# A change to a kernel

A Trainium2 kernel in raw Bass. Each change is traced through the code before it is run; then its result is given, and at the end why.

## The inputs

From the reference program:

~~~python
D_MODEL = 1024
BATCH = 1
SEQ = 512
DEPTH = 2
BLOCK = 128
EPS = 1e-6
HEAD_DIM = 64
SB_HEADS = 8
SW_HEADS = 8
SW_KV_HEADS = 2
SW_GROUP = SW_HEADS // SW_KV_HEADS
WINDOW = 128
SB_WIDTH = SB_HEADS * HEAD_DIM
SW_Q_WIDTH = SW_HEADS * HEAD_DIM
SW_KV_WIDTH = SW_KV_HEADS * HEAD_DIM
EVEN_SPLITS = [SB_WIDTH, SB_WIDTH, SB_WIDTH, SW_Q_WIDTH, SW_KV_WIDTH, SW_KV_WIDTH]
EVEN_IN_WIDTH = sum(EVEN_SPLITS)
EVEN_OUT_WIDTH = SB_WIDTH + SW_Q_WIDTH
REL_BUCKETS = 32
REL_MAX_DIST = 128
MLA_HEADS = 16
MLA_NOPE_DIM = 64
MLA_ROPE_DIM = 32
MLA_V_DIM = 64
MLA_Q_RANK = 384
MLA_KV_RANK = 256
MLA_DOWN_WIDTH = MLA_Q_RANK + MLA_KV_RANK + MLA_ROPE_DIM
ROPE_THETA = 10000.0
FFN_HIDDEN = -(-8 * D_MODEL // (3 * 256)) * 256
N_EVEN = (DEPTH + 1) // 2
N_ODD = DEPTH // 2
F32 = jnp.float32
DEPTH_2 = 1
MIX_DIM = D_MODEL
RWKV_HEADS = 8
RWKV_HEAD_DIM = 64
RWKV_DIM = RWKV_HEADS * RWKV_HEAD_DIM
LORA_W = 64
LORA_A = 64
LORA_G = 128
DIFF_HEADS = 4
DIFF_HEAD_DIM = 64
Q_BLOCK = 128
def setup_inputs(seed=0):
    out = dict(first_inputs(seed))
    for name, value in second_inputs(seed + 1).items():
        if name != "x":
            out[name + "_2"] = value
    return out
def setup_inputs(seed=0):
    import zlib
    import numpy as np
    out = dict(_drawn_inputs(seed))
    spreads = {}
    factors = {'even_sinks': 2.958,
     'mla_q_norm': 8.0,
     'mla_kv_norm': 7.014,
     'k_k_2': 8.0,
     'ln_x_b_2': 5.959,
     'lambda_q1_2': 4.301,
     'lambda_k1_2': 4.157,
     'lambda_q2_2': 5.789,
     'conv_b_2': 3.486}
    for name, (base, spread) in spreads.items():
        noise = np.random.default_rng([zlib.crc32(name.encode()), seed]).standard_normal(out[name].shape)
        drawn = base * np.exp(spread * noise) if base else spread * noise
        out[name] = __import__('jax').numpy.asarray(drawn.astype(out[name].dtype))
    for name, factor in factors.items():
        out[name] = (out[name] * factor).astype(out[name].dtype)
    return out
~~~

## The kernel

This version passes the check below. Parts that the changes do not touch are left out, as marked.

~~~python
from contextlib import ExitStack
import math
import numpy as np
import concourse.bass as bass
from concourse import mybir
F32 = mybir.dt.float32
F32R = mybir.dt.float32r
BF16 = mybir.dt.bfloat16
I32 = mybir.dt.int32
ACT = mybir.ActivationFunctionType
ALU = mybir.AluOpType
AX = mybir.AxisListType
P = 128
SEQ = 512
D = 1024
# ... lines 16 to 24 left out
CH = 64
NCH = SEQ // CH
LAM_INIT = 0.8 - 0.6
BL = 32
UW = 2048
CONST_COLS = {}
def constants():
# ... lines 32 to 34 left out
    def put(name, a):
        full = np.zeros((P, a.shape[1]), np.float32)
        full[: a.shape[0]] = a
        at = sum(c.shape[1] for c in cols)
# ... lines 39 to 82 left out
VECTORS = [("attn_norm", 16), ("ffn_norm", 16), ("final_norm", 8), ("ln_attn_pre_2", 8), ("ln_attn_post_2", 8),
# ... lines 84 to 87 left out
def units_of(stages, d):
    units = []
    def rows(w, k0, kt, n0, n):
        return w[k0 * P:(k0 + kt) * P, n0:n0 + n].rearrange("(t p) n -> p t n", p=P)
# ... lines 92 to 126 left out
    first = {}
    for n, (name, _) in enumerate(units):
# ... lines 129 to 137 left out
def build(nc, d, out, scratch, stages):
    units, first = units_of(stages, d)
# ... lines 140 to 155 left out
    with ExitStack() as ctx:
# ... lines 157 to 160 left out
        banks = ctx.enter_context(nc.psum_tensor("banks", [P, 8 * 512], F32))
        bank = [banks[:, 512 * i:512 * (i + 1)] for i in range(8)]
        nconst = d["const_cols"].shape[1]
        con = sb("con", [P, nconst])
# ... lines 165 to 171 left out
        with nc.sbuf_tensor("under_split", [P, 2 * KT * SEQ], F32) as under_split:
            pass
        XH = sb("XH", [P, KT, SEQ], F32R)
        XL = sb("XL", [P, KT, SEQ], F32R)
        w_raw = sb("w_raw", [P, 2, UW])
        w_hi = sb("w_hi", [P, 2, UW], F32R)
        w_lo = sb("w_lo", [P, 2, UW], F32R)
        ARENA = 101 * 256
        with nc.sbuf_tensor("under_arena", [P, ARENA], F32R) as under_arena:
            pass
        arena = sb("arena", [P, ARENA])
        def C(name):
            at, n = CONST_COLS[name]
            return con[:, at:at + n]
        ident = C("ident")
        taken = [0]
        def region(n, *shape):
            a = arena[:, taken[0]:taken[0] + n]
            taken[0] += n
            assert taken[0] <= ARENA, taken[0] * 4
            if len(shape) == 2:
                return a.rearrange("p (a b) -> p a b", b=shape[1])
            if len(shape) == 3:
                return a.rearrange("p (a b c) -> p a b c", b=shape[1], c=shape[2])
            if len(shape) == 4:
                return a.rearrange("p (a b c e) -> p a b c e", b=shape[1], c=shape[2], e=shape[3])
            return a
# ... lines 199 to 204 left out
        w_loaded = [sem("w_loaded0"), sem("w_loaded1")]
        w_hi_ready = sem("w_hi_ready")
# ... lines 207 to 277 left out
        ot_turned = sem("ot_turned")
        ot_hi = sem("ot_hi")
        ot_lo = sem("ot_lo")
# ... lines 281 to 348 left out
        gn_gate = sem("gn_gate")
# ... lines 350 to 352 left out
        taken[0] = 0
        NS = region(1024, 2, 512)
        NTMP = region(1024, 2, 512)
# ... lines 356 to 359 left out
        taken[0] = base0
        xtok = region(4096, ST, D)
        vrow = region(3 * P, 3, P)
        taken[0] = base0
# ... lines 364 to 386 left out
        QL_AT = [sb_at + 1280 + 512 * t for t in range(3)] + [1280]
        SBL_AT = [sb_at + 3072 + 1280 * i for i in range(3)] + [otok_at]
        def sb_tile(n, lower=False):
            at = (qa_at, ka_at)[n // 4] + 512 * (n % 4)
            if lower:
                at = QL_AT[n] if n < 4 else base0 + 512 * (n - 4)
# ... lines 393 to 399 left out
        taken[0] = base0
# ... lines 401 to 411 left out
        early_hi, early_lo = (under_arena[:, at:at + 1024].rearrange("p (a b) -> p a b", b=512) for at in early_at)
        taken[0] = base1
# ... lines 414 to 416 left out
        latent_at = taken[0]
        region(ST * D)
        PTm = arena[:, latent_at:latent_at + 4 * 512].rearrange("p (a b) -> p a b", b=512)
        pair_hi, pair_lo = (under_arena[:, latent_at + 2048 + 512 * i:latent_at + 2560 + 512 * i] for i in range(2))
# ... lines 421 to 425 left out
        assert taken[0] == early_at[1]
        taken[0] = base1
# ... lines 428 to 432 left out
        lora1 = region(SEQ)
        decay = region(4 * 4 * NCH, 4, 4, NCH)
        base2 = taken[0]
        qd = region(8 * SEQ, 8, SEQ)
        kd = region(8 * SEQ, 8, SEQ)
        vd = [NTMP[:, 0, :]] + [region(512) for _ in range(3)]
        taken[0] -= 3 * 512
# ... lines 440 to 446 left out
        wup = NTMP
        resets = NS[:, 0, :]
        taken[0] = base0
# ... lines 450 to 452 left out
        raw_a, raw_b = (w_raw[:, (first["mix_out"] + i) % 2, :] for i in range(2))
# ... lines 454 to 457 left out
        Xc = XTs
        otok_d = under_split[:, 6144:8192].rearrange("p (b a d) -> p a b d", b=4, a=4)
        outer = NS.rearrange("p a b -> p (a b)")
        taken[0] = base2
        KV = region(512, 2, 4, CH)
        KKtok = region(512, 2, 4, CH)
# ... lines 464 to 473 stand in the diff
        Aq = region(NCH * 4 * BL, NCH * 4, BL)
        VAtok = region(1024, 2, 2, 4, CH)
        taken[0] = base0
        Xi = region(1024, 2, 512)
        XiT = region(1024, 2, 512)
        sinks = small[:, 0:8]
# ... lines 480 to 484 left out
        wneg, wsum, wrinv = (small[:, at:at + 8].rearrange("p (a k) -> p a k", k=2) for at in (90, 106, 188))
# ... lines 486 to 506 left out
        def rwkv_tile(j):
            if j >= 12:
                return (lora0, lora1)[j - 12]
            return (rr, kk, vv)[j // 4][:, j % 4, :]
        c0 = vcol["conv_w_2"]
        def V3(i, c, tap, half):
            at = c0 + 44 * tap + 22 * half + c
            return vec[:, bass.ds(i * 2 + at, 1)]
        def VB(i, c, half):
            at = vcol["conv_b_2"] + 22 * half + c
            return vec[:, bass.ds(i * 2 + at, 1)]
        OT_TILES = {"even": 4, "mla": 8, "mix2": 4}
        OT_AT = {"even": 4, "mla": 0, "mix2": 4}
# ... lines 520 to 522 left out
        for half in range(2):
            ATT[f"mla{half}"] = dict(g0=24 * half, list=[(2 * p + e, i, tiles) for p in range(4)
                                                         for i, tiles in enumerate(causal_groups()) for e in range(2)])
# ... lines 526 to 530 left out
        ot_base = {}
# ... lines 532 to 615 left out
        read_of = units_read()
# ... lines 617 to 654 left out
        def compact(b, at=0):
            return pairs(bank[b][:, at:at + 4 * CH])
        def two_banks(b, at=0):
# ... lines 658 to 674 left out
        VAR, GATE = (4, 5), (6, 7)
# ... lines 676 to 679 left out
        EVEN_OUT = ((0, 7), (2, 2), (1, 7), (3, 2))
# ... lines 681 to 684 left out
        SBOFF = {0: 0, 1: 512, 3: 896, 2: 1024}
# ... lines 686 to 692 left out
        def _(sp):
            sp.dma_start(con[:, 0:2 * P], d["const_cols"][:, 0:2 * P]).then_inc(setup_loaded, 16)
            sp.dma_start(vrow[:, :, :], d["vec_rows"].rearrange("(a p) n -> p a n", p=P)).then_inc(setup_loaded, 16)
            def load(slot, src):
                kt, n = src.shape[1], src.shape[2]
                dst = w_raw[:, slot, 0:kt * n].rearrange("p (t n) -> p t n", n=n)
                sp.dma_start(dst, src).then_inc(w_loaded[slot], 16)
# ... lines 700 to 736 left out
            def half_unit(half):
                rows = slice(KT // 2 * half, KT // 2 * (half + 1))
# ... lines 739 to 743 left out
            sp.dma_start(*half_unit(1)).then_inc(w_loaded[0], 16)
# ... lines 745 to 747 left out
            sp.dma_start(con[:, 2 * P:nconst], d["const_cols"][:, 2 * P:nconst]).then_inc(consts_loaded, 16)
            u = 2
            while u < NU:
                stage = units[u][0]
                if stage.endswith("_up"):
                    gate, up, _ = ffn_weights(stage[:4])
# ... lines 754 to 771 left out
                else:
# ... lines 773 to 775 left out
                    if u == first["mix_out"] + 1:
                        sp.wait_ge(rw_t, NCH)
                    load_plain(u)
                    u += 1
            for t in range(ST):
                rows = slice(P * t, P * (t + 1))
                for n in range(2):
# ... lines 783 to 787 left out
                    sp.dma_start(out[0][rows, cols], fin[:, t, cols]).then_inc(stored, 16)
            sp.wait_ge(stored, 16 * 2 * ST)
        @block.gpsimd
        def _(pool):
# ... lines 792 to 822 left out
            for s in stages:
# ... lines 824 to 830 left out
                if s == "ffn2":
                    sum_squares("post")
                    at = vcol["ln_ffn_post_2"]
# ... lines 834 to 845 left out
                if s == "mix2":
# ... lines 847 to 853 left out
                    pool.dma_start(wup[0:64, 0, :], d["w_decay_up_2"][0]).then_inc(wup_loaded, 16)
                    pool.dma_start(wup[64:128, 0, :], d["w_iclr_up_2"][0]).then_inc(wup_loaded, 16)
                    pool.dma_start(wup[:, 1, :], d["w_gate_up_2"][0]).then_inc(wup_loaded, 16)
# ... lines 857 to 863 left out
                    pool.wait_ge(w_lo_ready, first["mix_out"])
# ... lines 865 to 867 left out
                    pool.wait_ge(*read_of[first["mix_out"] - 1])
# ... lines 869 to 911 left out
        def _(act):
# ... lines 913 to 919 left out
            def split(u):
                if u >= NU:
                    return
                act.wait_ge(w_loaded[u % 2], 16 * (u // 2 + 1))
                if u >= 2:
                    act.wait_ge(*read_of[u - 2])
                for to, frm in split_pieces(u, w_raw, w_hi):
                    last = act.activation(to, frm, ACT.Copy)
                last.then_inc(w_hi_ready, 1)
# ... lines 929 to 953 left out
            def turned_kept(k):
                act.wait_ge(turned, 10 + k + 1)
                act.activation(X[:, k, :], bank[TURN_BANK[k]][:, :], ACT.Copy).then_inc(turned_out, 1)
            def own_split(u):
                act.wait_ge(w_loaded[u % 2], 16 * (u // 2 + 1))
                act.wait_ge(gn_out, 4)
                act.wait_ge(rw_yc, NCH)
                act.activation(own_hi, w_raw[:, u % 2, :], ACT.Copy).then_inc(w_hi_ready, 1)
# ... lines 962 to 965 left out
            def attention(name, between=lambda n: None):
                A = ATT[name]
                groups, g0, h0 = A["list"], A["g0"], A["h0"]
                def evacuate(n):
                    g = g0 + n
                    h, gi, tiles = groups[n]
                    lo, hi = tiles[0][3], tiles[-1][3] + P * tiles[-1][2]
# ... lines 973 to 975 left out
                    act.activation(PTb[:, g % 2, lo:hi], bank[3 + g % 2][:, lo:hi], ACT.Copy).then_inc(at_pt, 1)
# ... lines 977 to 994 left out
            def latent_attention(half):
                A = ATT[f"mla{half}"]
                groups, g0 = A["list"], A["g0"]
                def evacuate(n):
                    g = g0 + n
                    h, gi, tiles = groups[n]
                    lo, hi = tiles[0][3], tiles[-1][3] + P * tiles[-1][2]
# ... lines 1002 to 1004 left out
                    act.activation(PTm[:, g % 4, lo:hi], bank[3 + g % 2][:, lo:hi], ACT.Copy).then_inc(at_pt, 1)
                def pair_high(p):
                    act.wait_ge(at_o, g0 + 6 * p + 6)
                    pp = 4 * half + p
                    act.activation(latent_pair(pp)[0], bank[5 + pp % 2][:, :], ACT.Copy).then_inc(ot_hi, 1)
# ... lines 1010 to 1027 left out
            def banded_attention():
                def evacuate(n):
# ... lines 1030 to 1033 left out
                    act.activation(PTw[:, n % 4, 0:2 * P * tiles], bank[n % 2][:, 0:2 * P * tiles],
                                   ACT.Copy).then_inc(wn_pt, 1)
# ... lines 1036 to 1054 left out
            def even_out_high(m):
                t, at = EVEN_OUT[m]
                act.wait_ge(wn_o, 8 if m < 2 else 16)
                act.activation(XH[:, 4 + t, :], bank[at][:, :], ACT.Copy).then_inc(ot_hi, 1)
# ... lines 1059 to 1068 left out
            def query_key_high(n):
                act.wait_ge(lin_free, lin_base["even"] + n + 1)
                act.activation(under_arena[:, sb_tile(n)], arena[:, sb_tile(n, True)], ACT.Copy).then_inc(sb_round, 1)
# ... lines 1072 to 1093 left out
            def out_pair(t):
                act.wait_ge(sb_o, 2 * t + 2)
                if t == 3:
                    act.wait_ge(*read_of[first["even_out"] - 1])
                act.activation(sb_out(t)[0], bank[SBOUT][:, :], ACT.Copy).then_inc(sb_ohi, 1)
# ... lines 1099 to 1113 left out
            def even():
                high("even", 0)
                act.wait_ge(w_first, 16)
                act.activation(w_hi[:, 0, 0:1024], w_raw[:, 0, 0:1024], ACT.Copy).then_inc(w_hi_ready, 1)
                for k in range(1, 4):
                    high("even", k)
                act.wait_ge(w_loaded[0], 16)
                act.activation(w_hi[:, 0, 1024:2048], w_raw[:, 0, 1024:2048], ACT.Copy).then_inc(w_hi_ready, 1)
# ... lines 1122 to 1142 left out
            def ffn_hidden_split(s, u0, j):
                for c in range(2):
                    k = 2 * j + c
                    to = XH[:, k % 4, :] if j else early_hi[:, c, :]
                    act.activation(to, hid[:, k, :], ACT.Copy).then_inc(hs_hi, 1)
            def ffn(s):
# ... lines 1149 to 1151 left out
                def up_high(i, last=False):
                    act.wait_ge(w_loaded[(u0 + 1) % 2], i * 16 + 16 * ((u0 + 1) // 2 + 1))
                    if isinstance(i, int) and not last:
                        act.wait_ge(*read_of[u0 - 1])
                    else:
                        act.wait_ge(u_ready, i * 2 + h0)
                    act.activation(w_hi[:, (u0 + 1) % 2, :], w_raw[:, (u0 + 1) % 2, :], ACT.Copy).then_inc(w_hi_ready, 1)
                def body(i):
# ... lines 1160 to 1171 left out
                    else:
                        act.wait_ge(w_loaded[u0 % 2], i * 16 + 16 * (u0 // 2 + 2))
                        act.wait_ge(g_ready, i * 2 + (h0 + 2))
                        act.activation(w_hi[:, u0 % 2, :], w_raw[:, u0 % 2, :], ACT.Copy).then_inc(w_hi_ready, 1)
# ... lines 1176 to 1204 left out
                with act.Fori(0, 4) as i:
                    for c in range(2):
                        slot = (u0 + c) % 2
                        act.wait_ge(w_loaded[slot], i * 16 + 16 * ((u0 + 2 + c) // 2 + 1))
                        act.wait_ge(w_used, i * 2 + (used_base[s] + 1 + c))
                        act.activation(w_hi[:, slot, :], w_raw[:, slot, :], ACT.Copy).then_inc(w_hi_ready, 1)
                        for e in range(2):
                            act.activation(XH[:, 2 * c + e:2 * c + e + 1, :],
                                           hid[:, bass.ds(i * 4 + (4 + 2 * c + e), 1), :], ACT.Copy).then_inc(hs_hi, 1)
# ... lines 1214 to 1233 left out
            def mla():
# ... lines 1235 to 1247 left out
                for k in range(3):
                    act.wait_ge(xh_free, xh_freed["mla"] + k + 1)
                    act.activation(XH[:, k, :], cq[:, k, :], ACT.Copy, scale=gain_of("q", k)).then_inc(norm_hi, 1)
                reciprocal_root("q", to=rstd1)
                L += 6
                for half in range(2):
                    for u in tok_units(f"mla_q{half}"):
                        split(u + 1)
                        for t in range(4):
                            h = 4 * (u - first[f"mla_q{half}"]) + t
                            act.wait_ge(lin_ready, L + h + 1)
                            act.activation(qc[0:64, h, :], bank[(L + h) % 4][0:64, :], ACT.Copy).then_inc(lin_act, 1)
# ... lines 1260 to 1262 left out
                        if half == 0 and u == first["mla_q0"]:
                            for i in range(2):
                                act.wait_ge(kv_normed, i + 1)
                                act.wait_ge(xh_free, xh_freed["mla"] + 3 + i + 1)
                                act.activation(XH[:, 3 + i, :], cq[:, 3 + i, :], ACT.Copy).then_inc(norm_hi, 1)
                    L += 8
                    for u in tok_units(f"mla_kv{half}"):
                        split(u + 1)
                        for t in range(4):
                            act.wait_ge(lin_ready, L + t + 1)
                            act.activation(kc[0:64, 2 * t, :], bank[(L + t) % 4][0:64, :], ACT.Copy).then_inc(lin_act, 1)
                    if half == 0:
                        act.wait_ge(krope_ready, 1)
                        act.activation(kc[64:128, :, :], krope[64:128, :].unsqueeze(1).broadcast_to([64, 8, SEQ]),
                                       ACT.Copy).then_inc(krope_spread, 1)
# ... lines 1278 to 1280 left out
            def mix2():
# ... lines 1282 to 1304 left out
                act.activation(lora1, lora1, ACT.Sigmoid).then_inc(rw_lora, 1)
# ... lines 1306 to 1334 left out
                act.activation(fac[:, :, 0:NCH - 1], facl[:, :, 0:NCH - 1], ACT.Exp, scale=-DS)
                act.wait_ge(rw_rk, 4)
                attention("diff")
                def inner_rows(first, last):
                    for h in range(2):
                        m = act.activation(Aq[quarter(2 * h), 4 * first:4 * last, :],
                                           Ak[quarter(2 * h), 4 * first:4 * last, quarter(1)], ACT.Copy)
# ... lines 1342 to 1344 left out
                inner_rows(1, NCH)
                def off_diagonal(c):
# ... lines 1347 to 1349 left out
                    for h in range(2):
                        r = quarter(2 * h + 1)
                        m = act.activation(Toff[r, :, :], pairs(off_block(c)[r, :]), ACT.Copy, scale=-1.0)
                    m.then_inc(rw_tl, 1)
                def values_by_token(c):
                    act.wait_ge(rw_turn, 2 * c + 1)
                    if c >= 2:
# ... lines 1357 to 1362 stand in the diff
                def diff_out(t):
                    act.wait_ge(ot_turned, turn_base["mix2"] + t + 1)
                    act.activation(diff_part(XH, t), diff_turned, ACT.Copy, scale=subg).then_inc(ot_hi, 1)
                keys_by_token(0)
                values_by_token(0)
                off_diagonal(0)
                for c in range(NCH):
# ... lines 1370 to 1372 left out
                    act.activation(by_pair(Pn), two_banks(0), ACT.Copy, scale=-1.0).then_inc(rw_pc, 1)
                    if 1 <= c <= 4:
                        diff_out(c - 1)
                    act.wait_ge(rw_u, c + 1)
                    if c >= 1:
                        act.wait_ge(rw_y, c)
                    act.activation(U, compact(1, 4 * CH), ACT.Copy).then_inc(rw_uc, 1)
                    if c == 0:
# ... lines 1381 to 1392 stand in the diff
                    act.activation(NS[:, t % 2, :], vv[:, t, :], ACT.Square).then_inc(gn_sq, 1)
                def group_rstd(t):
                    act.wait_ge(gn_var, t + 1)
                    if t >= 2:
                        act.wait_ge(gn_out, t - 1)
                    link(act.activation(XiT[:, t % 2, :], bank[VAR[t % 2]][:, :], ACT.Ln, scale=1.0 / 64,
                                        bias=epsb[:, 3:4]))
                    act.activation(XiT[:, t % 2, :], XiT[:, t % 2, :], ACT.Exp, scale=-0.5).then_inc(gn_rstd, 1)
                def group_high(t):
                    act.wait_ge(gn_out, t + 1)
                    act.activation(XH[:, t, :], Xi[:, t % 2, :], ACT.Copy).then_inc(gn_hi, 1)
                act.wait_ge(rw_yc, NCH)
# ... lines 1405 to 1413 left out
                for u in tok_units("mix_out"):
                    split(u + 1)
                    for t in range(2):
                        mean_square("post", 2 * (u - first["mix_out"]) + t)
                        if t == 0 and u == tok_units("mix_out")[-1]:
# ... lines 1419 to 1423 left out
            for s in stages:
                {"even": even, "mla": mla, "mix2": mix2}.get(s, lambda: ffn(s))()
        @block.vector
        def _(dve):
# ... lines 1428 to 1432 left out
            def split(u):
                if u >= NU:
                    return
                dve.wait_ge(w_hi_ready, units_split(u + 1))
                for (to, frm), (hi, _) in zip(split_pieces(u, w_raw, w_lo), split_pieces(u, w_raw, w_hi)):
                    last = dve.tensor_tensor(to, frm, hi.bitcast(F32), ALU.subtract)
                last.then_inc(w_lo_ready, 1)
            def low(name, p):
                k = tile_at(name, p)
                dve.wait_ge(norm_hi, split_base[name] + p + 1)
                dve.scalar_tensor_tensor(XL[:, k, :], X[:, k, :], gain_of(name, k), XH[:, k, :].bitcast(F32),
                                         ALU.mult, ALU.subtract).then_inc(norm_lo, 1)
# ... lines 1445 to 1503 left out
            def banded_attention():
                def maxima(n):
                    pair, i, tiles, _ = banded_keys(n)
# ... lines 1507 to 1531 left out
            def even_out_low(m):
                t, at = EVEN_OUT[m]
                dve.wait_ge(ot_hi, ot_base["even"] + m + 1)
                dve.tensor_tensor(XL[:, 4 + t, :], bank[at][:, :], XH[:, 4 + t, :].bitcast(F32),
                                  ALU.subtract).then_inc(ot_lo, 1)
# ... lines 1537 to 1542 left out
            def two_parts(h, piece):
# ... lines 1544 to 1546 left out
                at, to = sp_high[h % 2] + lo, SBL_AT[h % 4] + lo
                link(dve.tensor_copy(under_arena[:, at:at + n], SBL[h % 4][:, lo:lo + n]))
                dve.tensor_tensor(under_arena[:, to:to + n], SBL[h % 4][:, lo:lo + n],
                                  under_arena[:, at:at + n].bitcast(F32), ALU.subtract).then_inc(sb_sp, 1)
            def query_key_low(n):
                dve.wait_ge(sb_round, n + 1)
                dve.tensor_tensor(under_arena[:, sb_tile(n, True)], arena[:, sb_tile(n, True)], under_arena[:, sb_tile(n)].bitcast(F32),
                                  ALU.subtract).then_inc(sb_rest, 1)
            def out_pair_low(t):
                dve.wait_ge(sb_ohi, t + 1)
                hi, lo = sb_out(t)
                dve.tensor_tensor(lo, bank[SBOUT][:, :], hi.bitcast(F32), ALU.subtract).then_inc(sb_olo, 1)
# ... lines 1559 to 1579 left out
            def even():
                for f in range(KT):
# ... lines 1582 to 1585 left out
                    if f == 1:
                        dve.wait_ge(w_hi_ready, 1)
# ... lines 1588 to 1590 left out
                    if f == 4:
                        dve.wait_ge(w_hi_ready, 2)
# ... lines 1593 to 1595 left out
                for u in tok_units("even_qkv"):
# ... lines 1597 to 1632 left out
                    if j == 0:
# ... lines 1634 to 1641 left out
                        at = vcol["final_norm"]
                        dve.tensor_scalar(gain1c, vec[:, at:at + KT], 1.0 / 32, None, ALU.mult)
                        at2 = vcol["ln_attn_pre_2"]
                        dve.tensor_tensor(gain12, vec[:, at:at + KT], vec[:, at2:at2 + KT], ALU.mult).then_inc(gains_ready, 1)
# ... lines 1646 to 1694 left out
            def hidden_split(j):
                for c in range(2):
                    k = 2 * j + c
                    hi, to = (XH[:, k % 4, :], XL[:, k % 4, :]) if j else (early_hi[:, c, :], early_lo[:, c, :])
                    dve.wait_ge(hs_hi, hs_count[0] + 1)
                    dve.tensor_tensor(to, hid[:, k, :], hi.bitcast(F32), ALU.subtract).then_inc(hs_lo, 1)
                    hs_count[0] += 1
            hs_count = [0]
            def ffn(s):
# ... lines 1704 to 1706 left out
                def up_low(i):
                    dve.wait_ge(w_hi_ready, units_split(i * 2 + (u0 + 2)))
                    a = (u0 + 1) % 2
                    dve.tensor_tensor(w_lo[:, a, :], w_raw[:, a, :], w_hi[:, a, :].bitcast(F32),
                                      ALU.subtract).then_inc(w_lo_ready, 1)
                def up_low_next(i):
                    dve.wait_ge(w_hi_ready, units_split(i * 2 + (u0 + 3)))
                    a = u0 % 2
                    dve.tensor_tensor(w_lo[:, a, :], w_raw[:, a, :], w_hi[:, a, :].bitcast(F32),
                                      ALU.subtract).then_inc(w_lo_ready, 1)
# ... lines 1717 to 1769 left out
                with dve.Fori(0, 4) as i:
                    for c in range(2):
                        slot = (u0 + c) % 2
                        dve.wait_ge(w_hi_ready, units_split(i * 2 + (u0 + 3 + c)))
                        dve.tensor_tensor(w_lo[:, slot, :], w_raw[:, slot, :], w_hi[:, slot, :].bitcast(F32),
                                          ALU.subtract).then_inc(w_lo_ready, 1)
                        for e in range(2):
                            j = 2 * c + e
                            dve.wait_ge(hs_hi, i * 4 + (hs0 + j + 1))
                            dve.tensor_tensor(XL[:, j:j + 1, :], hid[:, bass.ds(i * 4 + (4 + j), 1), :],
                                              XH[:, j:j + 1, :].bitcast(F32), ALU.subtract).then_inc(hs_lo, 1)
# ... lines 1781 to 1870 left out
            def latent_attention(half):
# ... lines 1872 to 1893 left out
                def pair_low(p):
                    pp = 4 * half + p
                    hi, lo = latent_pair(pp)
                    dve.wait_ge(ot_hi, ot_base["mla"] + pp + 1)
                    dve.tensor_tensor(lo, bank[5 + pp % 2][:, :], hi.bitcast(F32), ALU.subtract).then_inc(ot_lo, 1)
# ... lines 1899 to 1906 left out
            def mla():
# ... lines 1908 to 1937 left out
                for half in range(2):
                    for u in tok_units(f"mla_q{half}"):
# ... lines 1940 to 1952 left out
                        if half == 0 and u == first["mla_q0"]:
                            for n in range(2):
                                dve.wait_ge(norm_hi, split_base["kv"] + n + 1)
                                dve.tensor_tensor(XL[:, 3 + n, :], cq[:, 3 + n, :], XH[:, 3 + n, :].bitcast(F32),
                                                  ALU.subtract).then_inc(norm_lo, 1)
# ... lines 1958 to 1974 left out
            def mix2():
# ... lines 1976 to 2019 left out
                def value(j):
                    at = 256 * (j // 4)
# ... lines 2022 to 2069 left out
            def own_split(u):
                dve.wait_ge(w_hi_ready, units_split(u + 1))
                dve.tensor_tensor(own_lo, w_raw[:, u % 2, :], own_hi.bitcast(F32), ALU.subtract).then_inc(w_lo_ready, 1)
# ... lines 2073 to 2086 left out
            def decays(t):
# ... lines 2088 to 2096 left out
                dve.tensor_tensor(RT[:, 0, :], RT[:, 4, :], sgw[:, t, :], ALU.subtract).then_inc(rw_d, 1)
# ... lines 2098 to 2110 left out
            def rwkv_chunks(difference, squared, square_sum):
# ... lines 2112 to 2129 left out
                def diff_low(t):
                    dve.wait_ge(ot_turned, turn_base["mix2"] + t + 1)
                    dve.wait_ge(ot_hi, ot_base["mix2"] + t + 1)
                    dve.scalar_tensor_tensor(diff_part(XL, t), diff_turned, subg, diff_part(XH, t).bitcast(F32),
                                             ALU.mult, ALU.subtract).then_inc(ot_lo, 1)
# ... lines 2135 to 2149 left out
                for c in range(NCH):
                    if c >= 1:
                        added(c - 1)
                    if c + 1 < NCH:
# ... lines 2154 to 2161 left out
                        if c == 0:
                            dve.tensor_tensor(by_pair(new), two_banks(2), by_pair(rate), ALU.mult).then_inc(rw_st, 1)
                        else:
                            link(dve.tensor_tensor(by_pair(new), by_pair(S[:, c % 2, :, :]), two_banks(2), ALU.add))
                            dve.tensor_tensor(new, new, rate, ALU.mult).then_inc(rw_st, 1)
                        inverse(c + 1)
# ... lines 2168 to 2175 stand in the diff
                    dve.wait_ge(gn_rstd, t + 1)
                    if t >= 2:
                        dve.wait_ge(gn_hi, t - 1)
                    link(dve.scalar_tensor_tensor(y, y, V("ln_x_w_2", t), XiT[:, t % 2, :], ALU.mult, ALU.mult))
                    dve.wait_ge(gn_gate, t + 1)
                    dve.scalar_tensor_tensor(Xi[:, t % 2, :], y, V("ln_x_b_2", t), bank[GATE[t % 2]][:, :],
                                             ALU.add, ALU.mult).then_inc(gn_out, 1)
                def low(t):
                    dve.wait_ge(gn_hi, t + 1)
                    dve.tensor_tensor(XL[:, t, :], Xi[:, t % 2, :], XH[:, t, :].bitcast(F32), ALU.subtract)\
                       .then_inc(gn_lo, 1)
                dve.wait_ge(rw_yc, NCH)
# ... lines 2188 to 2199 left out
            dve.tensor_copy(identR[:, :], ident).then_inc(setup_ready, 1)
# ... lines 2201 to 2203 left out
            for s in stages:
                {"even": even, "mla": mla, "mix2": mix2}.get(s, lambda: ffn(s))()
        @block.tensor
        def _(pe):
# ... lines 2208 to 2212 left out
            def columns(name, src=rstd):
                pe.wait_ge(rstd_ready, norm_use[name] + 1)
                for s in range(ST):
                    m = pe.transpose(bank[5][:, P * s:P * (s + 1)], src[:, P * s:P * (s + 1)], ident)
                m.then_inc(rcol_turned, 1)
            def feature_tile(u, kt, n, cols, M, x0, L, first_k=True, last_k=True, release=False, to=None):
                hi, lo = wv(u, n, kt)
                to = L % 4 if to is None else to
                for k in range(kt):
                    for j, (w, x) in enumerate(((hi, XH), (hi, XL), (lo, XH))):
# ... lines 2223 to 2227 left out
            def feature_pair(u, n, cols, L, name):
                hi, lo = wv(u, n, KT)
# ... lines 2230 to 2238 left out
            def token_tile(u, kt, n, cols, N, x0, s, L, to=None):
                hi, lo = wv(u, n, kt)
# ... lines 2241 to 2246 left out
            def late_unit(u, cols, L):
                hi, lo = wv(u, 256, KT)
# ... lines 2249 to 2258 left out
            def unit(u):
                pe.wait_ge(w_lo_ready, u + 1)
# ... lines 2261 to 2326 left out
            def latent_attention(half, L):
# ... lines 2328 to 2351 left out
                def values(n):
# ... lines 2353 to 2356 left out
                    if gi == 0 and pp >= 2:
                        pe.wait_ge(ot_lo, ot_base["mla"] + pp - 1)
# ... lines 2359 to 2384 left out
            def banded_attention():
# ... lines 2386 to 2396 left out
                def values(n):
                    pair, i, tiles, _ = banded_keys(n)
# ... lines 2399 to 2401 left out
                    if n == 8:
                        pe.wait_ge(ot_lo, ot_base["even"] + 2)
# ... lines 2404 to 2427 left out
            def out_rows(n, k, to=None, release=False):
                hi, lo = wv(first["even_out"] + n // 2, 256, KT)
# ... lines 2430 to 2437 left out
            def fill_rows(step):
                for n, k in EVEN_FILL.get(step, ()):
                    if n == 0 and k < 4:
                        pe.wait_ge(sb_olo, k + 1)
                    if n == 0 and k == 4:
                        pe.wait_ge(ot_lo, ot_base["even"] + 2)
# ... lines 2444 to 2446 left out
            def even_out(L):
# ... lines 2448 to 2451 left out
                pe.wait_ge(ot_lo, ot_base["even"] + 3)
                out_rows(0, 5)
                pe.wait_ge(ot_lo, ot_base["even"] + 4)
# ... lines 2455 to 2488 left out
            def suffix(h):
                for piece, keys in enumerate(((3, 2, 1), (0,))):
                    pe.wait_ge(sb_sp, 2 * h + piece + 1)
                    for j in keys:
                        bk, c = SBANK[j]
                        o = bank[SBSET[h % 2][bk]]
                        for e in range(3, j - 1, -1):
                            n, at = SEQ - P * e, SBOFF[e]
# ... lines 2497 to 2561 left out
            def even():
# ... lines 2563 to 2574 left out
                for u in tok_units("even_qkv"):
# ... lines 2576 to 2578 left out
                    if j == 0:
                        hi, lo = wv(u, 256, KT)
# ... lines 2581 to 2584 left out
                        pe.wait_ge(w_hi_ready, 1)
# ... lines 2586 to 2606 left out
                    if j == 1:
                        pe.wait_ge(w_hi_ready, units_split(u + 1))
# ... lines 2609 to 2639 left out
            def ffn(s):
                name = s if s != "ffn2" else "fpre"
                u0, h0 = first[s + "_up"], hid_base[s]
                def first_pair():
                    pe.wait_ge(w_lo_ready, u0 + 1)
                    hi, lo = wv(u0, 256, KT)
# ... lines 2646 to 2685 left out
                def pair(i, part):
                    pe.wait_ge(w_lo_ready, i * 2 + (u0 + part + 1))
                    for c in range(2):
# ... lines 2689 to 2696 left out
                        hi, lo = wv(u0 + part, 256, KT)
# ... lines 2698 to 2720 left out
                def down_unit(slot, stop, ready):
                    hi, lo = wv(slot, D, 2)
# ... lines 2723 to 2735 left out
                def first_down():
                    hi, lo = wv(u0, D, 2)
# ... lines 2738 to 2763 left out
            def latent_out(L):
                for u in tok_units("mla_out"):
                    unit(u)
                    hi, lo = wv(u, 256, KT)
                    for t in range(2):
# ... lines 2769 to 2771 left out
                        for n, pp in enumerate(range(KT) if first_tile else LATENT_OUT):
                            if first_tile and pp >= 6:
                                pe.wait_ge(ot_lo, ot_base["mla"] + pp + 1)
# ... lines 2775 to 2832 left out
            def mix2():
# ... lines 2834 to 2880 left out
                last_values = rwkv_chunks()
                group_norm(L, last_values)
                linear("mix_out", L + 2, skip=1)
# ... lines 2884 to 2895 left out
            def lora_up():
                pe.wait_ge(rw_lora, 1)
                pe.wait_ge(wup_loaded, 48)
                for n in range(8):
# ... lines 2900 to 2902 left out
                    r = slice(64 * part, 64 * part + 64)
                    pe.matmul(bank[PRE[n]][:, :], wup[r, 0, P * t:P * (t + 1)], lora0[r, :],
# ... lines 2905 to 2911 left out
            def inner(i):
                if i == 1:
                    pe.wait_ge(rw_ak, 1)
                pe.wait_ge(rw_keys, 2 * i + 2)
                for c in range(NCH):
                    for r in range(2):
                        for t in (2 * i, 2 * i + 1):
                            m = pe.matmul(bank[ABANK[token_slot(t, r)]][token_side(t), chunk(c)], aa[side(r), t, chunk(c)],
# ... lines 2920 to 2928 stand in the diff
                def key_rate(c, r):
                    for t in range(4):
                        m = pe.matmul(bank[5][token_side(t), part(token_slot(t, r))], aa[side(r), t, chunk(c)],
                                      KRr[side(r), t, chunk(c)], start=True, stop=True)
                    return m
                def key_key(c, t, r):
                    return pe.matmul(bank[4][token_side(t), part(token_slot(t, r), P)].rearrange("p (a b) -> p a b", a=2),
# ... lines 2936 to 2938 left out
                def turn_values():
                    for i in range(2):
                        pe.transpose(bank[6][:, part(i, P)], Tc[:, 1, part(i, P)], ident)
                    for i in range(2):
                        m = pe.transpose(bank[6][:, part(2 + i, P)], Tc[:, 2, part(i, P)], ident)
                    m.then_inc(rw_turn, 1)
                def turn_keys(c):
                    at = 4 * CH if c else 0
                    for i in range(2):
                        m = pe.transpose(bank[0 if c else 3][:, at + P * i:at + P * (i + 1)],
                                         Tc[:, 0, part(i, P)], ident)
# ... lines 2950 to 3025 left out
                def diff_kept(t):
                    pe.wait_ge(ot_lo, ot_base["mix2"] + t + 1)
# ... lines 3028 to 3050 left out
                for c in range(NCH):
# ... lines 3052 to 3101 left out
                    if c + 2 < NCH:
                        pe.wait_ge(rw_am, 2 * c + 3)
                    for t in range(4):
                        if c + 2 < NCH:
# ... lines 3106 to 3119 left out
                def last_values():
                    pe.wait_ge(pe_link, 2)
                    c = NCH - 1
                    for t in range(4):
                        out_state(c, t, 1)
                    for t in (1, 3):
                        out_values(c, t)
                        m = out_update(c, t)
                    m.then_inc(rw_y, 1)
                return last_values
            def group_norm(L, last_values):
                u = first["mix_out"]
                hi, lo = wv(u, 256, KT)
# ... lines 3133 to 3140 stand in the diff
                        pe.wait_ge(gn_rstd, t - 1)
                    pe.matmul(bank[VAR[t % 2]][:, :], C("half_ones"), NS[:, t % 2, :], start=True, stop=True)\
                      .then_inc(gn_var, 1)
                def rows(k, start=False, stop=False):
                    for t in range(2):
                        for j, (w, x) in enumerate(((hi, XH), (hi, XL), (lo, XH))):
                            m = pe.matmul(bank[(L + t) % 4][:, :], w[:, k, P * t:P * (t + 1)], x[:, k, :],
# ... lines 3148 to 3168 stand in the diff
            pe.wait_ge(setup_ready, 1)
            for j in range(5):
                pe.matmul(bank[2][:, 0:2 * P], sq_acc[:, 0:P], sq_acc[:, 0:2 * P], start=True, stop=True)
            pe.wait_ge(setup_loaded, 32)
            for j in range(3):
                m = pe.transpose(bank[0][:, P * j:P * (j + 1)], vrow[:, j, :], ident)
            m.then_inc(turned, 1)
            for s in stages:
                {"even": even, "mla": mla, "mix2": mix2}.get(s, lambda: ffn(s))()
# ... lines 3178 to 3182 left out
def kernel(**inputs):
# ... lines 3184 to 3187 left out
    rows = [np.asarray(inputs[n]).reshape(-1, P) for n, _ in VECTORS]
    rows.append(np.zeros((3 * P - sum(r.shape[0] for r in rows), P), np.float32))
    arrays["vec_rows"] = np.concatenate(rows)
# ... lines 3191 to 3201 left out
~~~

## The check

Each version is built for the chip and then run in the instruction-level simulator with its race detector on. The run must end, and the outputs must be finite and agree with the reference within bounds. A version can fail by a data race, a semaphore race, a deadlock, NaN or inf, wrong values, a read of memory that it has not written, or a refusal by the build. The simulator fills memory that was never written with NaN and refuses most reads of bytes that still belong to an earlier tile.

## Change 1, to the kernel above

~~~diff
--- before.py
+++ after.py
@@ -464,10 +464,14 @@
         Tc = region(3 * 4 * CH, 3, 4 * CH)
         Toff = region(4 * BL, 4, BL)
         bonus_in = region(4 * CH, 4, CH)
+        gate_parts = [taken[0] + 512 * i for i in range(3)]
         taken[0] = base2 + 4096
         late_xt = region(2048)
         AR = region(1024, 2, 2, 4 * CH)
         S = region(512, 2, 4, CH)
+        gate_parts.append(taken[0])
+        region(512)
+        lora_hi, lora_lo, up_hi, up_lo = (under_arena[:, at:at + 512] for at in gate_parts)
         XTbd = [x.rearrange("p (a b) -> p a b", b=P) for x in (under_split[:, 4096:6144], late_xt)]
         Pn, U = (NS[:, i, 0:4 * CH].rearrange("p (a b) -> p a b", b=CH) for i in range(2))
         taken[0] = base0
@@ -1357,6 +1361,14 @@
                         act.wait_ge(rw_y, c - 1)
                     act.activation(VAtok[:, c % 2, :, :, :].rearrange("p a t d -> p (a t d)"), bank[6][:, :],
                                    ACT.Copy).then_inc(rw_tok, 1)
+                def split_half(u, h):
+                    half = slice(UW // 2 * h, UW // 2 * (h + 1))
+                    if h == 0:
+                        act.wait_ge(w_loaded[u % 2], 16 * (u // 2 + 1))
+                        act.wait_ge(*read_of[u - 2])
+                    m = act.activation(w_hi[:, u % 2, half], w_raw[:, u % 2, half], ACT.Copy)
+                    if h == 1:
+                        m.then_inc(w_hi_ready, 1)
                 def keys_by_token(c):
                     act.wait_ge(rw_turn, 2 * c + 2)
                     act.activation(KKtok[:, c % 2, :, :], turned_keys(c), ACT.Copy).then_inc(rw_tok, 1)
@@ -1381,12 +1393,15 @@
                         act.wait_ge(sub_sum, 1)
                         link(act.activation(ssd, ssd, ACT.Ln, scale=1.0 / 128, bias=epsb[:, 1:2]))
                         act.activation(ssd, ssd, ACT.Exp, scale=-0.5).then_inc(sub_rstd, 1)
-                    if c == NCH - 1:
-                        split(first["mix_out"])
                     if c + 1 < NCH:
                         off_diagonal(c + 1)
                         keys_by_token(c + 1)
                         values_by_token(c + 1)
+                    if c in (3, 4):
+                        to, frm = ((lora_hi, lora1), (up_hi, wup[:, 1, :]))[c - 3]
+                        act.activation(to, frm, ACT.Copy).then_inc(ot_hi, 1)
+                    if c in (5, 6):
+                        split_half(first["mix_out"], c - 5)
                 def group_square(t):
                     if t >= 2:
                         act.wait_ge(gn_var, t - 1)
@@ -2168,8 +2183,13 @@
                         by_rates(c + 1)
                         if c < 4:
                             diff_scaled(c)
+                        if c in (4, 5):
+                            n = c - 4
+                            to, frm, hi = ((lora_lo, lora1, lora_hi), (up_lo, wup[:, 1, :], up_hi))[n]
+                            dve.wait_ge(ot_hi, ot_base["mix2"] + 5 + n)
+                            dve.tensor_tensor(to, frm, hi.bitcast(F32), ALU.subtract).then_inc(ot_lo, 1)
+                split(first["mix_out"])
                 added(NCH - 1)
-                split(first["mix_out"])
             def group_norm():
                 def finish(t):
                     y = vv[:, t, :]
@@ -2920,9 +2940,6 @@
                                           KRk[side(r), t, chunk(c)], start=True, stop=True)
                         if c == NCH - 1:
                             m.then_inc(rw_a, 1)
-            def fill(n, b=1):
-                for _ in range(n):
-                    pe.matmul(bank[b][:, :], ident, con[:, 0:512], start=True, stop=True)
             def rwkv_chunks():
                 def part(t, n=CH):
                     return slice(n * t, n * (t + 1))
@@ -3133,8 +3150,11 @@
                 def gate(t):
                     if t >= 2:
                         pe.wait_ge(gn_out, t - 1)
-                    pe.matmul(bank[GATE[t % 2]][:, :], wup[:, 1, P * t:P * (t + 1)], lora1,
-                              start=True, stop=True).then_inc(gn_gate, 1)
+                    if t == 0:
+                        pe.wait_ge(ot_lo, ot_base["mix2"] + 6)
+                    for j, (w, x) in enumerate(((up_hi, lora_hi), (up_hi, lora_lo), (up_lo, lora_hi))):
+                        m = pe.matmul(bank[GATE[t % 2]][:, :], w[:, P * t:P * (t + 1)], x, start=(j == 0), stop=(j == 2))
+                    m.then_inc(gn_gate, 1)
                 def variance(t):
                     pe.wait_ge(gn_sq, t + 1)
                     if t >= 2:
@@ -3148,21 +3168,21 @@
                                           start=(start and j == 0), stop=(stop and j == 2))
                         if stop:
                             m.then_inc(lin_ready, 1)
+                last_values()
                 gate(0)
-                last_values()
+                unit(u)
+                rows(4, start=True)
+                variance(0)
                 pe.wait_ge(rw_yc, NCH)
                 gate(1)
-                variance(0)
                 variance(1)
-                unit(u)
-                rows(4, start=True)
                 rows(5)
+                rows(6)
                 variance(2)
                 gate(2)
-                rows(6)
+                rows(7)
                 variance(3)
                 gate(3)
-                rows(7)
                 for k in range(4):
                     pe.wait_ge(gn_lo, k + 1)
                     rows(k, stop=(k == 3))
~~~

### Trace

1. The hunks, in order.
 - Layout: four 512-wide places (`gate_parts`), viewed F32R as `lora_hi, lora_lo, up_hi, up_lo`.
 - ACT: `split_half(u, h)`, touching `w_hi`, `w_raw`, `w_hi_ready`.
 - ACT chunk loop: `split(first["mix_out"])` at c = 7 goes. Copies of `lora1` and `wup[:, 1, :]` come at c = 3, 4, each raising `ot_hi`; halves come at c = 5, 6.
 - DVE loop: two subtractions at c = 4, 5 wait on `ot_hi` and raise `ot_lo`; `split` moves ahead of `added(NCH - 1)`.
 - PE: `fill` is removed.
 - PE gate: three F32R matmuls into `bank[GATE[t % 2]]`, with an `ot_lo` wait at t = 0.
 - PE group norm: `last_values`, `gate(0)`, `unit(u)`, `rows(4)` and `variance(0)` now precede the `rw_yc` wait.

2. Do the new places overlap something live? From base2: KV 512, KKtok 512, Tc 768, Toff 128, bonus_in 256, total 2176. The first three are 2176–2688, 2688–3200, 3200–3712, below `late_xt` at 4096. Then late_xt ends at 6144, AR at 7168, S at 7680, and the fourth is 7680–8192. `qd` and `kd` cover 0–8192, and both belong to the diff attention. ACT runs `attention("diff")` before the chunk loop. `vd[1]` starts at 8192. `Aq` and `VAtok` restart at base0, as before. The peak does not grow past the end of `kd`, so the overlap question closes on the printed layout.

3. Who writes the sources? `lora1` receives an in-place Sigmoid on ACT; `wup[:, 1, :]` comes by DMA, and PE waits `wup_loaded, 48` in `lora_up` before the chunks. `lora_hi` and `up_hi` are written by ACT as F32R, and `lora_lo` and `up_lo` by DVE after an `ot_hi` wait, with `hi.bitcast(F32)`. PE waits `ot_base["mix2"] + 6` on `ot_lo` in `gate(0)`. The four buffers are SBUF [128, 512], and each gate product is 128 by 512 in one bank with start only at j = 0. Shapes and operands hold.

4. `split_half`: at c = 5, h = 0 waits for the load and `read_of[u - 2]`, then copies columns 0–1023. At c = 6, h = 1 copies 1024–2047 and raises `w_hi_ready` once, the same single increment as `split`. DVE's `split` waits for that count after its loop. Could ACT stall at c = 5 for a load that needs a later chunk? The printed wait `sp.wait_ge(rw_t, NCH)` concerns only unit first + 1. Any other condition on the first unit's load is left out; no cycle is printed.

5. PE reorder: `rows(4, start=True)` writes banks L % 4 and (L + 1) % 4 before `rw_yc`. Does an unread chunk output live there? The previous code had the `rw_yc` wait directly before `gate(1)`, which writes bank 7, and ran `gate(0)` on bank 6 before `last_values()`. That fits an output in bank 7, although `out_values` is left out. U and Pn, in banks 0 and 1, are read by ACT before `rw_uc`. `variance(0)` waits `gn_sq`, which ACT raises only after its own `rw_yc, NCH` wait, so bank 4 is not early. `gate(1)` still follows `rw_yc`. No printed collision follows.

6. `fill` is removed as a definition only. No call is printed; the remaining places where one could stand are left out.

7. Count `ot_hi` on ACT, relative to `ot_base["mix2"]`. `OT_TILES` gives mix2 four tiles. The old run is `diff_out(0..3)` at c = 1, 2, 3, 4, giving 1, 2, 3, 4. In the new loop, `diff_out(c - 1)` stands early in a trip and the new copy at its end.
 - c = 1: diff_out(0) → 1.
 - c = 2: diff_out(1) → 2.
 - c = 3: diff_out(2) → 3; at the end `lora_hi` → 4.
 - c = 4: diff_out(3) → 5; at the end `up_hi` → 6.

 So value 4 now means `lora_hi`, not the fourth diff tile.

8. Which waits use 4, 5 and 6? DVE `lora_lo` waits for 5, met by diff_out(3); `lora_hi` is earlier on the same ACT queue, which the Trainium skill's ScalarE and PSUM pages describe as strict FIFO, so that subtraction is covered. `up_lo` waits for 6, which is right. The old wait in `diff_low(t)` is `dve.wait_ge(ot_hi, ot_base["mix2"] + t + 1)`; for t = 3 this is 4. It passes after `lora_hi`, while `diff_part(XH, 3)` is written by diff_out(3) in ACT's next trip.

9. Does the other wait of `diff_low(3)` order it? `dve.wait_ge(ot_turned, turn_base["mix2"] + t + 1)` is raised by PE's transpose, and diff_out(3) waits for the very same value. Once the fourth turn lands, ACT may write `diff_part(XH, 3)` while DVE reads it: a read against an unordered write. The engines run independently, so nothing in those two lines separates them.

10. Could the place of `diff_low(3)` in the DVE loop order it? The call is left out. After diff_out(3), ACT does U and raises `rw_uc`; PE's state product from U is read by DVE in the `new` update of c = 4. A call after that update would be ordered. Yet the lines from the update through `inverse(c + 1)`, `by_rates(c + 1)`, `diff_scaled(c)` to the new block are printed and contain no direct call to `diff_low`. Its likely place is therefore in the left-out lines ahead of the update, where DVE has little reason to be behind ACT's diff_out(3). A left-out wait for the state just before it could still save it.

11. Is `ot_lo` consistent? With diff_low(3) before the end of trip c = 4, the counts run 4, 5, 6 and `gate(0)` waits for 6. `diff_kept(3)` waits for 4, reached by diff_low(3), yet that no longer implies that the high part is finished.

12. Weighing: the layout, gate operands and group norm order hold on the printed lines; the load wait at c = 5 is not decided by them. The one fault that follows from printed counts is the `ot_hi` increment of `lora_hi` landing between the third and fourth diff tile, which lets `diff_low(3)` read XH unordered with diff_out(3). ACT's increments are ordered among themselves, so the expected report is a data race on XH rather than a semaphore race, subject to the left-out place of `diff_low`.

Verdict before the run: it fails with a data race (chance of passing: 30 in 100).

### Result

The version failed with a data race.

~~~text
PsumBankConflict: PSUM bank conflict (core 0): DVE READ(banks) and the earlier Activation READ(banks) both use PSUM bank 2, partitions 0-31, and nothing orders them: the earlier instruction is Activation instruction #760 and engine DVE is only synchronized with Activation instructions through #758.
Prior Instruction I-2530 : ACT Activation wait:S[ot_turned]>=4 out=[dt.float32r@XH_set+3584:[[4096, 128], [1, 512]]] in=[dt.float32@banks_set+1280:[[4096, 128], [512, 2], [1, 256]], 0, dt.float32@small_set+158:[[200, 128], [1, 1]], 0] func=ActivationFunctionType.Copy  update:S[ot_hi]++1
Current Instruction I-5099 : DVE TensorScalarPtr wait:S[ot_hi]>=16 out=[dt.float32r@XL_set+3584:[[4096, 128], [1, 512]]] in=[dt.float32@banks_set+1280:[[4096, 128], [512, 2], [1, 256]], dt.float32@small_set+158:[[200, 128], [1, 1]], dt.float32@XH_set+3584:[[4096, 128], [1, 512]]] op0=AluOpType.mult reverse0=False op1=AluOpType.subtract reverse1=False apply_transpose=False is_tensor_scalar_addr=False is_scalar_tensor_tensor=True is_tensor_tensor_scan=False negate_second_output=False  update:S[ot_lo]++1
~~~

## Trying a fix

Steps 7 and 8 found it: DVE I-5099 waits `ot_hi`>=16, the fourth count, which `lora_hi` supplies. ACT I-2530, `diff_out(3)`, raises the fifth. Both read bank 2 unordered; the same pair shares XH+3584. The diff tiles need counts 1 to 4, the gate copies 5 and 6.

~~~diff
--- before.py
+++ after.py
@@ -1398,6 +1398,6 @@
                         keys_by_token(c + 1)
                         values_by_token(c + 1)
-                    if c in (3, 4):
-                        to, frm = ((lora_hi, lora1), (up_hi, wup[:, 1, :]))[c - 3]
+                    if c in (4, 5):
+                        to, frm = ((lora_hi, lora1), (up_hi, wup[:, 1, :]))[c - 4]
                         act.activation(to, frm, ACT.Copy).then_inc(ot_hi, 1)
                     if c in (5, 6):
@@ -2184,6 +2184,6 @@
                         if c < 4:
                             diff_scaled(c)
-                        if c in (4, 5):
-                            n = c - 4
+                        if c in (5, 6):
+                            n = c - 5
                             to, frm, hi = ((lora_lo, lora1, lora_hi), (up_lo, wup[:, 1, :], up_hi))[n]
                             dve.wait_ge(ot_hi, ot_base["mix2"] + 5 + n)
~~~

`diff_out(3)` now raises count 4, `lora_hi` 5 and `up_hi` 6, so every printed wait names its own writer. DVE subtracts one trip after each copy, still inside `c + 1 < NCH`, which avoids a new wait within one trip; `gate(0)` still gets its sixth `ot_lo`. The remaining risk is a hidden second fault: the earlier `rows(4)` and `w_hi` halves rest on left-out lines. Chance of passing: 77 in 100.

The patched version passed the check.

The pass bears out the forecast: no second fault showed behind the first, neither at `rows(4)` nor at the `w_hi` halves; the patched version was not run on a chip. The patch cures the fault. It gives up one trip of earliness for both copies and both subtractions. A semaphore of their own for the two copies would be another place to mend. The ACT hunk was not run without the DVE hunk, so the need for the DVE hunk is not proven.

## Why change 1 failed

A wait for at least a count names a writer by the order of the increments alone. Before the change, the printed mix2 increments of `ot_hi` came from `diff_out` in tile order, so `t + 1` stood for tile t. `ot_turned` cannot replace it, because both readers start from that same turn.

A run on a chip could go wrong too. The Trainium skill's PSUM page says overlapping ScalarE and VectorE reads of one bank and quadrant raise `PSUM_COLLISION` and return wrong data, and XH could be read before it is written.

The trace in hindsight. The verdict was right. Steps 7 and 8 decided it: the recounted values put `lora_hi` on the value that `diff_low(3)` awaits.

Step 5 is false in "U and Pn, in banks 0 and 1": both are SBUF views of `NS`; PSUM holds only the sources that ACT copies into them. Step 12's "expected report is a data race on XH" missed the place: the message names bank 2, read by both.

Step 8's strict FIFO rests on the PSUM and TensorE pages, and its conclusion holds. Step 10 rested on the left-out `diff_low` call; the race shows that no wait there orders it. Step 11's early `diff_kept(3)` has the same cause, and the patched version closes it. Step 4's load doubt and step 5's reordering stand unchanged in the patched version, which passed in simulation.

To carry over. When a new instruction increments a semaphore that existing waits count by position, list all increments in issue order and recheck what each old threshold now stands for, including the waits that the diff leaves untouched.
